# A change to a kernel

A Trainium2 kernel in raw Bass. Each change is traced through the code before it is run; then its result is given, and at the end why.

## The inputs

From the reference program:

~~~python
D_MODEL = 1024
BATCH = 1
SEQ = 512
DEPTH = 2
N_MIXERS = 2
EXPAND = 2
D_INNER = EXPAND * D_MODEL
HEAD_SIZE = 64
N_HEADS = D_INNER // HEAD_SIZE
LORA_DECAY = 64
LORA_A = 64
LORA_V = 32
N_LERP = 6
CONV_WIDTH = 3
N_RWKV = (DEPTH + 1) // 2
N_CONV = DEPTH // 2
RMS_EPS = 1e-6
GN_EPS = 64e-5
L2_EPS = 1e-12
DEPTH_2 = 1
CHUNK = 64
Q_BLOCK = 128
MIX = D_MODEL
W_LRU = MIX // 2
LRU_BLOCKS = 8
LRU_BW = W_LRU // LRU_BLOCKS
LRU_C = 8.0
CONV_A = 4
SB_HEADS = 4
SB_DH = MIX // 4 // SB_HEADS
SB_W = SB_HEADS * SB_DH
DF_HEADS = 4
DF_DV = MIX // 4 // DF_HEADS
DF_DQK = DF_DV // 2
DF_W = DF_HEADS * DF_DV
D_FF = ((8 * D_MODEL // 3 + 255) // 256) * 256
CONV_FF = 3
EPS = 1e-6
IN_SIZES = [W_LRU, W_LRU, SB_W, SB_W, SB_W, DF_W, DF_W, DF_W]
P_IN = sum(IN_SIZES)
_drawn_inputs = setup_inputs
def setup_inputs(seed=0):
    out = dict(first_inputs(seed))
    for name, value in second_inputs(seed + 1).items():
        if name != "x":
            out[name + "_2"] = value
    return out
def setup_inputs(seed=0):
    import zlib
    import numpy as np
    out = dict(_drawn_inputs(seed))
    spreads = {}
    factors = {'a_w1': 3.423,
     'a_w2': 3.43,
     'a_lnw': 3.863,
     'a_lnb': 3.524,
     'norm1_g_2': 3.2,
     'conv_a_b_2': 8.134,
     'b_rgate_2': 34.947,
     'b_igate_2': 32.836,
     'lam_k1_2': 8.0,
     'subln_g_2': 27.882,
     'norm2_g_2': 11.216,
     'conv_ff_b_2': 23.057,
     'final_g_2': 22.881}
    for name, (base, spread) in spreads.items():
        noise = np.random.default_rng([zlib.crc32(name.encode()), seed]).standard_normal(out[name].shape)
        drawn = base * np.exp(spread * noise) if base else spread * noise
        out[name] = __import__('jax').numpy.asarray(drawn.astype(out[name].dtype))
    for name, factor in factors.items():
        out[name] = (out[name] * factor).astype(out[name].dtype)
    return out
~~~

## The kernel

This version passes the check below. Parts that the changes do not touch are left out, as marked.

~~~python
from contextlib import ExitStack
import numpy as np
import concourse.bass as bass
from concourse import mybir
ALU = mybir.AluOpType
ACT = mybir.ActivationFunctionType
AX_X = mybir.AxisListType.X
F32 = mybir.dt.float32
F32R = mybir.dt.float32r
P = 128
T = 512
D = 1024
DC = D // P
DI = 2048
IC = DI // P
HD = 64
NCH = T // HD
TB = T // P
LORA = 64
# ... lines 20 to 24 left out
FC = DFF // P
# ... lines 26 to 29 left out
DIST = [0, 1 * P, 3 * P, 6 * P, 10 * P]
# ... lines 31 to 80 left out
def need(eng, sem, n):
    if isinstance(n, int) and n <= 0:
        return
    eng.wait_ge(sem, n)
def apart(eng):
    eng.nop(nofuse=True)
class Sems:
    def __init__(self, nc, ctx, phase):
        self.nc, self.ctx, self.phase, self.have = nc, ctx, phase, {}
# ... lines 90 to 94 left out
    def clear(self):
        numbers = sorted(s.num for s in self.have.values())
        first = 0
        for n in range(1, len(numbers) + 1):
            if n == len(numbers) or numbers[n] != numbers[n - 1] + 1:
                self.nc.gpsimd.sem_clear(range(numbers[first], numbers[n - 1] + 1))
                first = n
        self.nc.all_engine_barrier()
def products(pe, out, w_hi, w_lo, x_hi, x_lo, ks, first=True, last=True):
    for n, k in enumerate(ks):
        w = slice(n * P, (n + 1) * P)
        pe.matmul(out, w_hi[:, w], x_hi[:, k, :], start=(first and n == 0), stop=False)
        pe.matmul(out, w_hi[:, w], x_lo[:, k, :], start=False, stop=False)
        m = pe.matmul(out, w_lo[:, w], x_hi[:, k, :], start=False, stop=(last and n == len(ks) - 1))
    return m
def split_lo(dve, lo, full, hi):
    return dve.tensor_tensor(lo, full, hi.bitcast(F32), ALU.subtract)
# ... lines 112 to 120 left out
def norm_factor(act, S, tag, bank, rstd, eps):
    act.activation(rstd, bank, ACT.Ln, bias=eps).then_inc(S(tag + "_ln"), 1)
    act.wait_ge(S(tag + "_ln"), 1)
    act.activation(rstd, rstd, ACT.Exp, scale=-0.5).then_inc(S(tag + "_rstd"), 1)
# ... lines 125 to 139 left out
def head_vector(dve, S, K, gain, rstd, tmp, split):
    hi, lo = K["h"]
# ... lines 142 to 159 left out
    for first in (0, half):
        for pair in (0, 2):
# ... lines 162 to 171 left out
def program(nc, ins, out, stop_after=None):
    with ExitStack() as top:
        def sbt(ctx, name, shape, dt=F32, side="left"):
            return ctx.enter_context(nc.sbuf_tensor(name, shape, dt, side=side))
        def pair(ctx, name, chunks, side="left"):
            return [sbt(ctx, name + part, [P, chunks, T], F32R, side) for part in ("_hi", "_lo")]
        psum = top.enter_context(nc.psum_tensor("bank", [P, 8, T], F32))
        bank = [psum[:, i, :] for i in range(8)]
        con = sbt(top, "con", [P, NCON])
        par = sbt(top, "par", [P, NPAR])
        eps = sbt(top, "eps", [P, 3])
        C = {n: con[:, CCOL[n]:CCOL[n] + k] for n, k in CONSTS}
        V = {n: par[:, PCOL[n]:PCOL[n] + k // P] for n, k in PARAMS}
        K = dict(nc=nc, ins=ins, out=out, bank=bank, psum=psum, C=C, V=V, eps=eps, con=con, par=par, sbt=sbt, pair=pair)
# ... lines 186 to 192 stand in the diff
                rwkv_phase(K)
# ... lines 194 to 220 left out
        with ExitStack() as right:
# ... lines 222 to 224 left out
            project_phase(K, "down", ff, FC, "w_down", norm="final_g_2", squares=False, store=True)
def lerp_phase(K):
# ... lines 227 to 250 stand in the diff
                half = slice(n * DC // 2, (n + 1) * DC // 2)
                sp.dma_start(x[:, half, :], ins["x"][:, half, :]).then_inc(S(f"x{n}"), 16)
# ... lines 253 to 268 stand in the diff
                pool.memset(eps[:, n:n + 1], v).then_inc(S("eps"), 1)
            pool.wait_ge(S("param"), 16)
            for n, (name, a, b) in enumerate((("a_w0", 0.5, 0.0), ("a_a0", 0.5, 0.0), ("a_ka", 0.5, 0.0),
# ... lines 272 to 274 left out
            for j in range(DC):
                pool.wait_ge(S("norm_out"), j + 1)
                pool.tensor_tensor(xx[:, j, 1:T], h[:, j, 0:T - 1], h[:, j, 1:T], ALU.subtract).then_inc(S("xx"), 1)
        @block.scalar
        def _(act):
            act.wait_ge(S("eps"), 3)
# ... lines 281 to 299 stand in the diff
                    act.activation(hidden[0:LORA, :], bank[1][0:LORA, :], ACT.Tanh).then_inc(S("hid"), 1)
# ... lines 301 to 362 stand in the diff
                split(n)
            for j in range(DC):
                dve.wait_ge(S("norm_out"), j + 1)
                dve.tensor_scalar(xx[:, j, 0:1], h[:, j, 0:1], -1.0, None, ALU.mult).then_inc(S("xx0"), 1)
                if j + 2 < DC:
# ... lines 368 to 407 stand in the diff
        NTG = sbt(ctx, "NTG", [P, TB, 2, P])
# ... lines 409 to 415 left out
        chan = sbt(ctx, "chan", [P, 2, 6])
        affine = sbt(ctx, "affine", [P, 2])
        block = ctx.enter_context(nc.Block())
        G = bank[0:2]
# ... lines 420 to 425 left out
        pairs = lambda ap: ap.rearrange("p (b t) -> p b t", t=2 * HD)
        thin = lambda ap: ap.rearrange("p (b t) -> p b t", t=HD)
        parity = lambda ap: ap.rearrange("p (b j t) -> p b j t", j=2, t=HD)
# ... lines 429 to 435 stand in the diff
            def loop(eng):
# ... lines 437 to 441 left out
                step(IC - 2)
                step(IC - 1)
# ... lines 444 to 457 stand in the diff
                load(c)
        @block.gpsimd
        def _(pool):
# ... lines 461 to 508 left out
            finish(IC - 1, 1)
        @block.scalar
        def _(act):
# ... lines 512 to 529 stand in the diff
                need(act, S("kap"), 2 * n)
                need(act, S("ends"), n)
                act.activation(e1[:, :], cum[:, :], ACT.Exp).then_inc(S("exp"), 1)
                act.wait_ge(S("exp"), 2 * n + 1)
                act.activation(cum[:, :], cum[:, :], ACT.Exp, scale=-1.0).then_inc(S("exp"), 1)
# ... lines 535 to 541 stand in the diff
                act.activation(nn[:, :], kk[:, :], ACT.Square).then_inc(S("nsq"), 1)
            def logs(c, n):
                if c is not None:
                    act.wait_ge(S("var_mm"), c + 1)
                    act.activation(yv[:, :], ROT[0][:, :], ACT.Ln, bias=eps[:, 1:2]).then_inc(S("yln"), 1)
# ... lines 547 to 572 left out
            def step(c, p=None):
                last = isinstance(c, int) and c == IC - 1
                first = isinstance(c, int) and c == 0
# ... lines 576 to 583 left out
                if not last:
                    exps(c + 1)
# ... lines 586 to 596 stand in the diff
                logs(None if first else c - 1, None if last else c + 1)
                roots(None if first else c - 1, None if last else c + 1)
                for h in range(2):
                    act.wait_ge(S("tkg_mm"), 2 * c + h + 1)
# ... lines 601 to 653 stand in the diff
                pe.matmul(ROT[0][:, :], C["head_mean"], yv[:, :], start=True, stop=True).then_inc(S("var_mm"), 1)
            def key_sums(n):
                pe.wait_ge(S("nsq"), n + 1)
                pe.matmul(ROT[0][:, :], C["head_sum"], nn[:, :], start=True, stop=True).then_inc(S("nn_mm"), 1)
            def bonus_sums(n):
                pe.wait_ge(S("bon"), n + 1)
# ... lines 660 to 702 left out
            def step(c, p=None):
# ... lines 704 to 713 stand in the diff
                need(pe, S("st"), 7 * c)
                apart(pe)
                scores(bet, X, q).then_inc(S("la_mm"), 1)
                pe.wait_ge(S("bonus"), c + 1)
                apart(pe)
# ... lines 719 to 725 stand in the diff
                        turn(c, 0)
                    if lv == 2:
                        turn(c, 2)
                    if lv == 3:
                        turn(c, 3)
# ... lines 731 to 743 stand in the diff
                    for h in range(2):
                        for j in range(2):
                            m = pe.matmul(ROT[1][rows[j], (2 * b + h) * HD:(2 * b + h + 1) * HD], MK[rows[j], h, b, 0, :],
# ... lines 747 to 750 left out
                for i in range(NCH):
                    b, j = divmod(i, 2)
# ... lines 753 to 759 stand in the diff
                    key_sums(c + 1)
# ... lines 761 to 763 left out
                for h in range(2):
                    for b in range(TB):
                        for j in range(2):
# ... lines 767 to 773 stand in the diff
                apart(pe)
# ... lines 775 to 801 left out
                for i in range(1, NCH):
# ... lines 803 to 814 left out
                    for h in range(2):
# ... lines 816 to 824 stand in the diff
            for _ in gemm(0, 0):
# ... lines 826 to 832 left out
        def _(dve):
# ... lines 834 to 836 left out
                dve.tensor_copy(chan[:, q, :], mixpar[:, n, 0:6]).then_inc(S("chan"), 1)
# ... lines 838 to 840 left out
            def decay(n):
                dve.wait_ge(S("ld"), n + 1)
# ... lines 843 to 851 stand in the diff
                dve.wait_ge(S("kp"), n + 1)
                dve.wait_ge(S("exp"), 2 * n + 2)
                need(dve, S("turn_mm"), 4 * (n - 1) + 2)
                dve.tensor_tensor(kd[:, :], kp[:, :], cum[:, :], ALU.mult).then_inc(S("kd"), 1)
            def clamp(n):
                dve.wait_ge(S("nn_mm"), n + 1)
                dve.tensor_scalar(nn[:, :], ROT[0][:, :], 1e-24, None, ALU.max).then_inc(S("nclamp"), 1)
            def normed(n):
# ... lines 860 to 866 stand in the diff
                                         op0=ALU.mult, op1=ALU.mult).then_inc(S("bon"), 1)
            def removals(n):
                dve.wait_ge(S("b"), n + 1)
                need(dve, S("turn_mm"), 4 * (n - 1) + 3)
# ... lines 871 to 877 stand in the diff
                dve.wait_ge(S("yrs"), c + 1)
# ... lines 879 to 886 left out
            def step(c, p=None):
                q = c % 2 if p is None else p
                last = isinstance(c, int) and c == IC - 1
                first = isinstance(c, int) and c == 0
# ... lines 891 to 909 left out
                for lv in range(LV):
# ... lines 911 to 918 left out
                    dve.wait_ge(S("up_mm"), LV * c + lv + 1)
                    up = dve.tensor_tensor(invT[:, :, :, :], invT[:, :, :, :], heads(half), ALU.add)
                    if lv < LV - 1:
                        up.then_inc(S("up"), 1)
                        dve.wait_ge(S("up"), (LV - 1) * c + lv + 1)
# ... lines 924 to 929 stand in the diff
                dve.wait_ge(S("phi_mm"), c + 1)
                for j in range(2):
                    at = slice(2, 7, 2) if j == 0 else slice(1, 6, 2)
# ... lines 933 to 952 left out
                if not first:
# ... lines 954 to 959 stand in the diff
            clamp(0)
            decayed_keys(0)
# ... lines 962 to 968 stand in the diff
            gated(IC - 1)
def inv_count(c, lv):
    return LVL * c + lv + 1
def project_phase(K, tag, src, kt, weights, norm=None, squares=True, load_x=False, store=False, full=None):
    nc, ins, bank, C, V, sbt, x = (K[n] for n in ("nc", "ins", "bank", "C", "V", "sbt", "x"))
    U = kt // 2
    with ExitStack() as ctx:
        S = Sems(nc, ctx, tag)
        raw = sbt(ctx, tag + "_raw", [P, 2, U * P])
        w_hi, w_lo = (sbt(ctx, tag + n, [P, 4, U * P], F32R) for n in ("_whi", "_wlo"))
        sq = sbt(ctx, tag + "_sq", [P, 2, T])
        rstd = sbt(ctx, tag + "_rstd", [P, T])
# ... lines 981 to 988 left out
        def _(sp):
            def load(n, q):
                for u in range(2):
                    need(sp, S("wlo"), 2 * (n - 1) + u + 1)
                    sp.dma_start(raw[:, u, :], ins[weights][n, :, u * U * P:(u + 1) * U * P])\
                        .then_inc(S(f"w{u}"), 16)
# ... lines 995 to 1001 left out
        def _(pe):
            def job(n, q):
                need(pe, S("added"), n - 1)
                for u in range(2):
                    pe.wait_ge(S("wlo"), 2 * n + u + 1)
                    if full is not None and isinstance(n, int) and n == 0:
                        for k in range(u * U, (u + 1) * U):
                            pe.wait_ge(S("src_lo"), k + 1)
                            m = products(pe, bank[q][:, :], w_hi[:, 2 * q + u, (k - u * U) * P:],
                                         w_lo[:, 2 * q + u, (k - u * U) * P:], src[0], src[1], [k], k == 0,
                                         k == kt - 1)
                    else:
                        m = products(pe, bank[q][:, :], w_hi[:, 2 * q + u, :], w_lo[:, 2 * q + u, :], src[0],
                                     src[1], range(u * U, (u + 1) * U), u == 0, u == 1)
                    m.then_inc(S("unit"), 1)
            loop(pe, job)
            if norm:
                norm_tensor(pe, S, "norm", C["row_mean"], sq, bank[5][:, :])
            if squares:
                norm_tensor(pe, S, "next", C["row_mean"], sq, bank[NORM_BANK][:, :])
        @block.scalar
        def _(act):
            def split(n, q):
                for u in range(2):
                    act.wait_ge(S(f"w{u}"), 16 * n + 16)
                    need(act, S("unit"), 2 * (n - 2) + u + 1)
                    act.activation(w_hi[:, 2 * q + u, :], raw[:, u, :], ACT.Copy).then_inc(S("whi"), 1)
                    if full is not None and isinstance(n, int) and n == 0:
                        for k in range(u * U, (u + 1) * U):
                            act.activation(src[0][:, k, :], full[:, k, :], ACT.Copy).then_inc(S("src_hi"), 1)
                    if load_x and isinstance(n, int) and n == 0 and u == 0:
                        act.dma_start(x[:, :, :], ins["x"]).then_inc(S("x"), 16)
# ... lines 1034 to 1041 left out
        def _(dve):
            def split(n, q):
                for u in range(2):
                    dve.wait_ge(S("whi"), 2 * n + u + 1)
                    split_lo(dve, w_lo[:, 2 * q + u, :], raw[:, u, :], w_hi[:, 2 * q + u, :])\
                        .then_inc(S("wlo"), 1)
                    if full is not None and isinstance(n, int) and n == 0:
                        for k in range(u * U, (u + 1) * U):
                            dve.wait_ge(S("src_hi"), k + 1)
                            split_lo(dve, src[1][:, k, :], full[:, k, :], src[0][:, k, :]).then_inc(S("src_lo"), 1)
# ... lines 1052 to 1067 left out
    nc, ins, bank, C, V, sbt, h, y = (K[n] for n in ("nc", "ins", "bank", "C", "V", "sbt", "h", "y"))
    JOBS = 4
    with ExitStack() as ctx:
        S = Sems(nc, ctx, "conv")
        raw = sbt(ctx, "conv_raw", [P, 2, DC * P])
        w_hi, w_lo = (sbt(ctx, "conv" + n, [P, JOBS, DC * P], F32R) for n in ("_whi", "_wlo"))
        full, u, cu, cv, th, gg, rstd = (K["gate"][:, n, :] for n in range(7))
        tmp = K["gate"][:, 7:9, :]
# ... lines 1076 to 1090 left out
            def load(n, q=None):
                for j in range(JOBS):
                    need(sp, S("wlo"), JOBS * n + j - 1)
                    sp.dma_start(raw[:, j % 2, :], ins["w_conv"][n, j]).then_inc(S(f"w{j % 2}"), 16)
# ... lines 1095 to 1108 left out
            def split(n, j):
                act.wait_ge(S(f"w{j % 2}"), 32 * n + 16 * (j // 2) + 16)
                need(act, S("mm"), JOBS * (n - 1) + j + 1)
                act.activation(w_hi[:, j, :], raw[:, j % 2, :], ACT.Copy).then_inc(S("whi"), 1)
# ... lines 1113 to 1143 left out
            def split(n, j):
                dve.wait_ge(S("whi"), JOBS * n + j + 1)
                split_lo(dve, w_lo[:, j, :], raw[:, j % 2, :], w_hi[:, j, :]).then_inc(S("wlo"), 1)
# ... lines 1147 to 1184 left out
                dve.tensor_tensor(full[:, :], cv[:, :], bank[4 * q + 3][:, :], ALU.mult).then_inc(S("full"), 1)
# ... lines 1186 to 1189 left out
def input_phase(K):
    nc, ins, bank, V, sbt, h, proj, vals, mixed = (K[n] for n in ("nc", "ins", "bank", "V", "sbt", "h", "proj",
                                                                  "vals", "mixed"))
    dist, lams = K["dist"], K["lams"]
    RING, NCHN, NTOK = 4, 16, 4
    NJ = NCHN + NTOK
# ... lines 1196 to 1198 left out
        S = Sems(nc, ctx, "in2")
        raw = sbt(ctx, "in2_raw", [P, RING, DC * P])
        w_hi, w_lo = (sbt(ctx, "in2" + n, [P, RING, DC * P], F32R) for n in ("_whi", "_wlo"))
        rstd, tmp = sbt(ctx, "in2_rstd", [P, T]), sbt(ctx, "in2_tmp", [P, 2, T])
# ... lines 1203 to 1209 left out
        rows = (slice(0, HD), slice(HD, P))
# ... lines 1211 to 1213 left out
            def load(i, s):
                need(sp, S("wlo"), RING * (i - 1) + s + 1)
                sp.dma_start(raw[:, s, :], ins["w_in2"][RING * i + s]).then_inc(S(f"w{s}"), 16)
# ... lines 1217 to 1271 left out
            def split(k):
                s = k % RING
                act.wait_ge(S(f"w{s}"), 16 * (k // RING) + 16)
                need(act, S("mm"), k - RING + 1)
                act.activation(w_hi[:, s, :], raw[:, s, :], ACT.Copy).then_inc(S("whi"), 1)
            def job(k):
                s = k % RING
                act.wait_ge(S("mm"), k + 1)
                if k + RING < NJ:
                    split(k + RING)
                dst, src = ((proj[:, k, :], bank[s][:, :]) if k < NCHN else
                            (vals[:, :, s * P:(s + 1) * P], bank[s][:, :].rearrange("p (b t) -> p b t", t=P)))
                act.activation(dst, src, ACT.Copy).then_inc(S("copied"), 1)
# ... lines 1285 to 1325 left out
            def split(k):
                s = k % RING
                dve.wait_ge(S("whi"), k + 1)
                split_lo(dve, w_lo[:, s, :], raw[:, s, :], w_hi[:, s, :]).then_inc(S("wlo"), 1)
# ... lines 1330 to 1405 left out
    nc, ins, bank, C, V, sbt, proj, vals, mixed = (K[n] for n in ("nc", "ins", "bank", "C", "V", "sbt", "proj",
                                                                  "vals", "mixed"))
# ... lines 1408 to 1410 left out
        S = Sems(nc, ctx, "mixer")
# ... lines 1412 to 1414 left out
        bias = t_("bias", [P, DIST[-1]])
# ... lines 1416 to 1421 left out
        rows = (slice(0, HD), slice(HD, P))
        block = ctx.enter_context(nc.Block())
        N = lambda i: T - i * P
# ... lines 1425 to 1429 left out
                pool.tensor_scalar(bias[:, :], dist[:, :], -SLOPE[n], None, ALU.mult).then_inc(S("bias"), 1)
# ... lines 1431 to 1566 left out
                    dve.tensor_tensor(sp_[:, i, 0:P], sp_[:, i, 0:P], C["before"], ALU.mult).then_inc(S("spm"), 1)
# ... lines 1568 to 1589 left out
                    dve.tensor_tensor(ex[:, i, 0:P], ex[:, i, 0:P], C["before"], ALU.mult).then_inc(S("wm"), 1)
# ... lines 1591 to 1596 left out
    nc, ins, bank, V, sbt, h, ff = (K[n] for n in ("nc", "ins", "bank", "V", "sbt", "h", "ff"))
    JOBS = 4
    with ExitStack() as ctx:
        S = Sems(nc, ctx, "up")
        raw = sbt(ctx, "up_raw", [P, 2, DC * P])
        w_hi, w_lo = (sbt(ctx, "up" + n, [P, JOBS, DC * P], F32R) for n in ("_whi", "_wlo"))
        z = sbt(ctx, "up_z", [P, 2, T])
        u = sbt(ctx, "up_u", [P, 2, T])
        th, full, rstd = (sbt(ctx, "up_" + n, [P, T]) for n in ("th", "full", "rstd"))
# ... lines 1606 to 1620 left out
            def load(n, q):
                for g in range(2):
                    need(sp, S("wlo"), 2 * (n - 1) + g + 1)
                    sp.dma_start(raw[:, g, :], ins["w_up"][n, g]).then_inc(S(f"w{g}"), 16)
# ... lines 1625 to 1640 left out
            def split(n, q, g):
                act.wait_ge(S(f"w{g}"), 16 * n + 16)
                need(act, S("mm"), 2 * (n - 2) + g + 1)
                act.activation(w_hi[:, 2 * q + g, :], raw[:, g, :], ACT.Copy).then_inc(S("whi"), 1)
# ... lines 1645 to 1672 left out
            def split(n, q, g):
                dve.wait_ge(S("whi"), 2 * n + g + 1)
                split_lo(dve, w_lo[:, 2 * q + g, :], raw[:, g, :], w_hi[:, 2 * q + g, :]).then_inc(S("wlo"), 1)
# ... lines 1676 to 1716 left out
    lora = np.concatenate([a["a_w1"][0], a["a_a1"][0]], 1)
    o["lora1"] = np.ascontiguousarray(lora.reshape(DC, P, P).transpose(1, 0, 2))
    lora = np.concatenate([a["a_w2"][0], a["a_a2"][0]], 0)
    o["lora2"] = np.ascontiguousarray(lora.reshape(P, IC, P).transpose(1, 0, 2))
    for n, name in enumerate("rkvg"):
        o["w_" + name] = tiles(a["a_w_in"][0, n])
# ... lines 1723 to 1740 left out
    ins = {n: nc.dram_tensor(f"in_{n}", a.shape, F32, kind="ExternalInput").ap() for n, a in arrays.items()}
# ... lines 1742 to 1746 left out
~~~

## The check

Each version is built for the chip and then run in the instruction-level simulator with its race detector on. The run must end, and the outputs must be finite and agree with the reference within bounds. A version can fail by a data race, a semaphore race, a deadlock, NaN or inf, wrong values, a read of memory that it has not written, or a refusal by the build. The simulator fills memory that was never written with NaN and refuses most reads of bytes that still belong to an earlier tile.

## Change 1, to the kernel above

~~~diff
--- before.py
+++ after.py
@@ -186,7 +186,8 @@
         with ExitStack() as right:
             gate = K["gate"] = sbt(right, "gate", [P, IC, T], side="right")
             with ExitStack() as left:
-                K["lerp"] = {n: sbt(left, f"lerp_{n}", [P, DC, T]) for n in "rkv"}
+                K["lerp"] = {n: pair(left, f"lerp_{n}", DC) for n in "kv"}
+                K["r_all"] = nc.dram_tensor("r_all", (IC, P, T), F32).ap()
                 K["hidden"] = sbt(left, "hidden", [P, T])
                 K["mixpar"] = sbt(left, "mixpar", [P, IC, 8])
                 lerp_phase(K)
@@ -227,24 +228,26 @@
     nc, ins, bank, C, V = (K[n] for n in ("nc", "ins", "bank", "C", "V"))
     eps, gate, lerp, hidden, mixpar = (K[n] for n in ("eps", "gate", "lerp", "hidden", "mixpar"))
     RING, JOBS = 2, 4
+    N = 2 * IC
     with ExitStack() as ctx:
         S = Sems(nc, ctx, "lerp")
         x = K["sbt"](ctx, "x_in", [P, DC, T])
         xx = K["sbt"](ctx, "xx", [P, DC, T])
-        tmp = [gate[:, 0:DC, :], x]
-        h = gate[:, DC:2 * DC, :]
-        xg_hi, xg_lo = K["pair"](ctx, "xg", DC)
+        tmp = [gate[:, 0:DC, :], gate[:, DC:2 * DC, :]]
+        h = x
+        x_hi, x_lo = K["pair"](ctx, "xg", DC)
         raw, w_hi, w_lo = (K["sbt"](ctx, "g_" + n, [P, RING, DC * P], t) for n, t in
                            (("raw", F32), ("hi", F32R), ("lo", F32R)))
-        tmp2 = K["sbt"](ctx, "xg_full", [P, 2, T])
-        wl = K["sbt"](ctx, "lora_w1", [P, DC, P])
-        sq = K["sbt"](ctx, "sq", [P, 2, T])
-        rstd = K["sbt"](ctx, "rstd", [P, T])
+        full = K["sbt"](ctx, "lerp_full", [P, 2, T])
+        wl = K["sbt"](ctx, "lora_w1", [P, DC, LORA])
+        sq = full
         thg = K["sbt"](ctx, "thg", [P, 2, T])
+        rstd = thg[:, 0, :]
         block = ctx.enter_context(nc.Block())
         mu = V["a_mu"].rearrange("p (j c) -> p j c", j=6)
         MU = {"r": 0, "w": 1, "k": 2, "v": 3, "a": 4, "g": 5}
-        dst = {"w": tmp[0], "a": tmp[1], **lerp}
+        SPLIT = [(name, j) for name in "gkvr" for j in range(DC)]
+        pairs = {"g": (x_hi, x_lo), "r": (x_hi, x_lo), **lerp}
         @block.sync
         def _(sp):
             for n in range(2):
@@ -253,16 +256,25 @@
                 if n == 0:
                     sp.dma_start(K["con"][:, :], ins["consts"]).then_inc(S("const"), 16)
             sp.dma_start(K["par"][:, :], ins["params"]).then_inc(S("param"), 16)
-            sp.dma_start(wl[:, :, :], ins["lora1"]).then_inc(S("wl"), 16)
-            def load(i, s):
-                n = RING * i + s
+            sp.dma_start(wl[:, :, :], ins["lora1"][:, :, 0:LORA]).then_inc(S("wl"), 16)
+            def load(n):
                 need(sp, S("wlo"), n - RING + 1)
-                sp.dma_start(raw[:, s, :], ins["w_g"][n]).then_inc(S(f"w{s}"), 16)
-            for s in range(RING):
-                load(0, s)
-            with sp.Fori(1, IC // RING) as i:
-                for s in range(RING):
-                    load(i, s)
+                sp.dma_start(raw[:, n % RING, :], ins["w_g" if n < IC else "w_r"][n % IC])\
+                    .then_inc(S(f"w{n % RING}"), 16)
+            def store(c):
+                sp.wait_ge(S("r_out"), c + 1)
+                sp.dma_start(K["r_all"][c], thg[:, c % 2, :]).then_inc(S(f"r_stored{c % 2}"), 16)
+            for n in range(N):
+                load(n)
+                if n == RING:
+                    sp.wait_ge(S("hid_mm"), 1)
+                    sp.dma_start(wl[:, :, :], ins["lora1"][:, :, LORA:P]).then_inc(S("wl"), 16)
+                if n >= IC + JOBS:
+                    store(n - IC - JOBS)
+            for c in range(IC - JOBS, IC):
+                store(c)
+            for k in range(2):
+                sp.wait_ge(S(f"r_stored{k}"), 16 * IC // 2)
         @block.gpsimd
         def _(pool):
             for n, v in enumerate((RMS_EPS, GN_EPS, 10 * LN2)):
@@ -281,19 +293,27 @@
             norm_squares(act, S, "norm", x, sq,
                          lambda j: act.wait_ge(S(f"x{2 * j // DC}"), 16) if 2 * j % DC == 0 else None)
             act.wait_ge(S("norm_sum"), DC)
-            norm_factor(act, S, "norm", bank[0][:, :], rstd[:, :], eps[:, 0:1])
+            norm_factor(act, S, "norm", bank[0][:, :], rstd, eps[:, 0:1])
             def split(n):
                 act.wait_ge(S(f"w{n % RING}"), 16 * (n // RING) + 16)
                 need(act, S("g_mm"), n - RING + 1)
                 act.activation(w_hi[:, n % RING, :], raw[:, n % RING, :], ACT.Copy).then_inc(S("whi"), 1)
+            def hi(e):
+                name, j = SPLIT[e]
+                act.wait_ge(S("lerp_full"), e + 1)
+                if name == "r" and j == 0:
+                    act.wait_ge(S("g_mm"), IC)
+                act.activation(pairs[name][0][:, j, :], full[:, e % 2, :], ACT.Copy).then_inc(S("lerp_hi"), 1)
             for n in range(RING):
                 split(n)
-            for j in range(DC):
-                act.wait_ge(S("lerp_g"), j + 1)
-                act.activation(xg_hi[:, j, :], tmp2[:, j % 2, :], ACT.Copy).then_inc(S("xg_hi"), 1)
-            for n in range(IC):
+            for e in range(DC):
+                hi(e)
+            for n in range(N):
                 act.wait_ge(S("g_mm"), n + 1)
-                if n + RING < IC:
+                if n == IC - 1:
+                    hi(3 * DC)
+                    hi(3 * DC + 1)
+                if n + RING < N:
                     split(n + RING)
                 if n == 2:
                     act.wait_ge(S("hid_mm"), 1)
@@ -301,62 +321,88 @@
                 if n == 6:
                     act.wait_ge(S("hid_mm"), 2)
                     act.activation(hidden[LORA:P, :], bank[1][LORA:P, :], ACT.Copy).then_inc(S("hid"), 1)
-                need(act, S("gate"), n - 1)
-                act.activation(thg[:, n % 2, :], bank[2 + n % JOBS][:, :], ACT.Tanh, scale=0.5).then_inc(S("thg"), 1)
+                if n < IC:
+                    need(act, S("gate"), n - 1)
+                    act.activation(thg[:, n % 2, :], bank[2 + n % JOBS][:, :], ACT.Tanh, scale=0.5).then_inc(S("thg"), 1)
+                    if n >= JOBS and n < JOBS + DC:
+                        hi(DC + 2 * (n - JOBS))
+                        hi(DC + 2 * (n - JOBS) + 1)
+                else:
+                    c = n - IC
+                    if c < 2:
+                        act.wait_ge(S("gate"), IC)
+                    else:
+                        act.wait_ge(S(f"r_stored{c % 2}"), 16 * (c // 2))
+                    act.activation(thg[:, c % 2, :], bank[2 + n % JOBS][:, :], ACT.Copy).then_inc(S("r_out"), 1)
+                if n == IC - 1:
+                    for e in range(3 * DC + 2, 4 * DC):
+                        hi(e)
         @block.tensor
         def _(pe):
             pe.wait_ge(S("const"), 16)
             norm_tensor(pe, S, "norm", C["row_mean"], sq, bank[0][:, :])
-            def job(i, s, ks=range(DC)):
-                n = JOBS * i + s
+            def job(n, ks=range(DC)):
                 if ks[0] == 0:
                     pe.wait_ge(S("wlo"), n + 1)
-                    need(pe, S("gate"), n - JOBS + 1)
-                at = s % RING
-                m = products(pe, bank[2 + s][:, :], w_hi[:, at, ks[0] * P:], w_lo[:, at, ks[0] * P:], xg_hi, xg_lo, ks,
-                             ks[0] == 0, ks[-1] == DC - 1)
+                    if n >= JOBS:
+                        if n - JOBS < IC:
+                            pe.wait_ge(S("gate"), n - JOBS + 1)
+                        else:
+                            pe.wait_ge(S("r_out"), n - JOBS - IC + 1)
+                at = n % RING
+                m = products(pe, bank[2 + n % JOBS][:, :], w_hi[:, at, ks[0] * P:], w_lo[:, at, ks[0] * P:],
+                             x_hi, x_lo, ks, ks[0] == 0, ks[-1] == DC - 1)
                 if ks[-1] == DC - 1:
                     m.then_inc(S("g_mm"), 1)
+            def pair_by_chunk(n, first):
+                for k in range(DC):
+                    pe.wait_ge(S("lerp_lo"), first + k + 1)
+                    for s in range(2):
+                        job(n + s, [k])
             def hiddens(n):
                 lo, hi = ((0, LORA), (LORA, P))[n]
+                pe.wait_ge(S("wl"), 16 * n + 16)
                 for j in range(DC):
                     pe.wait_ge(S("lerp"), DC * n + j + 1)
-                    m = pe.matmul(bank[1][lo:hi, :], wl[:, j, lo:hi], tmp[n][:, j, :], start=(j == 0),
+                    m = pe.matmul(bank[1][lo:hi, :], wl[:, j, :], tmp[n][:, j, :], start=(j == 0),
                                   stop=(j == DC - 1))
                 m.then_inc(S("hid_mm"), 1)
-            for k in range(DC):
-                pe.wait_ge(S("xg_lo"), k + 1)
-                for s in range(2):
-                    job(0, s, [k])
-            job(0, 2)
-            pe.wait_ge(S("wl"), 16)
+            pair_by_chunk(0, 0)
+            job(2)
             hiddens(0)
-            job(0, 3)
-            for s in range(JOBS):
-                job(1, s)
-                if s == 1:
+            job(3)
+            for n in range(JOBS, IC):
+                job(n)
+                if n == JOBS + 1:
                     hiddens(1)
-            with pe.Fori(2, IC // JOBS) as i:
-                for s in range(JOBS):
-                    job(i, s)
+            pair_by_chunk(IC, 3 * DC)
+            for n in range(IC + 2, N):
+                job(n)
         @block.vector
         def _(dve):
             dve.wait_ge(S("param"), 16)
             dve.wait_ge(S("norm_rstd"), 1)
             def normed(j):
                 dve.scalar_tensor_tensor(out=h[:, j, :], in0=x[:, j, :], scalar=V["a_norm"][:, j:j + 1],
-                                         in1=rstd[:, :], op0=ALU.mult, op1=ALU.mult).then_inc(S("norm_out"), 1)
-            def lerps(name, js=range(DC)):
+                                         in1=rstd, op0=ALU.mult, op1=ALU.mult).then_inc(S("norm_out"), 1)
+            def lerps(n, js=range(DC)):
                 for j in js:
-                    dve.scalar_tensor_tensor(out=dst[name][:, j, :], in0=xx[:, j, :],
-                                             scalar=mu[:, MU[name], j:j + 1], in1=h[:, j, :],
+                    dve.scalar_tensor_tensor(out=tmp[n][:, j, :], in0=xx[:, j, :],
+                                             scalar=mu[:, MU["wa"[n]], j:j + 1], in1=h[:, j, :],
                                              op0=ALU.mult, op1=ALU.add).then_inc(S("lerp"), 1)
             def split(n):
                 dve.wait_ge(S("whi"), n + 1)
                 split_lo(dve, w_lo[:, n % RING, :], raw[:, n % RING, :], w_hi[:, n % RING, :]).then_inc(S("wlo"), 1)
-            def lo(j):
-                dve.wait_ge(S("xg_hi"), j + 1)
-                split_lo(dve, xg_lo[:, j, :], tmp2[:, j % 2, :], xg_hi[:, j, :]).then_inc(S("xg_lo"), 1)
+            def whole(e):
+                name, j = SPLIT[e]
+                need(dve, S("lerp_lo"), e - 1)
+                dve.scalar_tensor_tensor(out=full[:, e % 2, :], in0=xx[:, j, :], scalar=mu[:, MU[name], j:j + 1],
+                                         in1=h[:, j, :], op0=ALU.mult, op1=ALU.add).then_inc(S("lerp_full"), 1)
+            def lo(e):
+                name, j = SPLIT[e]
+                dve.wait_ge(S("lerp_hi"), e + 1)
+                split_lo(dve, pairs[name][1][:, j, :], full[:, e % 2, :], pairs[name][0][:, j, :])\
+                    .then_inc(S("lerp_lo"), 1)
             normed(0)
             normed(1)
             for n in range(RING):
@@ -368,40 +414,58 @@
                     normed(j + 2)
                 dve.wait_ge(S("xx"), j + 1)
                 dve.wait_ge(S("xx0"), j + 1)
-                need(dve, S("xg_lo"), j - 1)
-                dve.scalar_tensor_tensor(out=tmp2[:, j % 2, :], in0=xx[:, j, :], scalar=mu[:, MU["g"], j:j + 1],
-                                         in1=h[:, j, :], op0=ALU.mult, op1=ALU.add).then_inc(S("lerp_g"), 1)
+                whole(j)
                 if j:
                     lo(j - 1)
             lo(DC - 1)
             split(RING)
             split(RING + 1)
-            lerps("w")
-            left = [(name, range(k, k + DC // 2)) for name in "arkv" for k in (0, DC // 2)]
+            lerps(0)
             dve.wait_ge(S("hid_mm"), 1)
-            for n in range(IC):
-                if n >= RING and n + RING < IC:
+            for n in range(N):
+                if n == IC - 1:
+                    for e in (3 * DC, 3 * DC + 1):
+                        lo(e)
+                        whole(e + 2)
+                if RING <= n < N - RING:
                     split(n + RING)
-                if n == IC // 2:
-                    dve.wait_ge(S("lerp"), DC * 5)
-                dve.wait_ge(S("thg"), n + 1)
-                dve.scalar_tensor_tensor(out=gate[:, n, :], in0=thg[:, n % 2, :], scalar=1.0,
-                                         in1=bank[2 + n % JOBS][:, :], op0=ALU.add, op1=ALU.mult)\
-                    .then_inc(S("gate"), 1)
-                if n < len(left):
-                    lerps(*left[n])
+                if n < IC:
+                    if n == IC // 2:
+                        dve.wait_ge(S("hid_mm"), 2)
+                    dve.wait_ge(S("thg"), n + 1)
+                    dve.scalar_tensor_tensor(out=gate[:, n, :], in0=thg[:, n % 2, :], scalar=1.0,
+                                             in1=bank[2 + n % JOBS][:, :], op0=ALU.add, op1=ALU.mult)\
+                        .then_inc(S("gate"), 1)
+                if n < 2:
+                    lerps(1, range(n * DC // 2, (n + 1) * DC // 2))
+                if JOBS <= n < JOBS + DC:
+                    e = DC + 2 * (n - JOBS)
+                    whole(e)
+                    whole(e + 1)
+                    lo(e)
+                    lo(e + 1)
+                if n == IC - 2:
+                    whole(3 * DC)
+                    whole(3 * DC + 1)
+                if n == IC - 1:
+                    for e in range(3 * DC + 2, 4 * DC):
+                        lo(e)
+                        if e + 2 < 4 * DC:
+                            whole(e + 2)
 def rwkv_phase(K):
     nc, ins, bank, psum, C, V = (K[n] for n in ("nc", "ins", "bank", "psum", "C", "V"))
     eps, gate, lerp, hidden, mixpar, sbt = (K[n] for n in ("eps", "gate", "lerp", "hidden", "mixpar", "sbt"))
     with ExitStack() as ctx:
         S = Sems(nc, ctx, "mix")
-        ring = {n: sbt(ctx, f"w_{n}", [P, DC * P]) for n in "krv"}
+        raw = {n: sbt(ctx, f"w_{n}", [P, DC * P]) for n in "kv"}
+        wts = {n: [sbt(ctx, f"w_{n}_{part}", [P, DC * P], F32R) for part in ("hi", "lo")] for n in "kv"}
         lora = sbt(ctx, "w_lora2", [P, P])
         kap, bet, kd, vT = (sbt(ctx, n, [P, T]) for n in ("kap", "bet", "kd", "vT"))
         rt, bonus = sbt(ctx, "rt", [P, 2, T]), sbt(ctx, "bonus", [P, 2, T])
         ends = sbt(ctx, "ends", [P, 2, NCH])
-        ld, cum, e1, tha, kp, kraw, kk, nn, rraw, bon = (
-            sbt(ctx, n, [P, T]) for n in ("ld", "cum", "e1", "tha", "kp", "kraw", "kk", "nn", "rraw", "bon"))
+        ld, cum, e1, tha, kp, kraw, kk, rraw = (
+            sbt(ctx, n, [P, T]) for n in ("ld", "cum", "e1", "tha", "kp", "kraw", "kk", "rraw"))
+        nn, bon = ld, kraw
         LA = sbt(ctx, "LA", [P, 2, TB, 2, HD])
         MK = sbt(ctx, "MK", [P, 2, TB, 2, HD])
         XK = sbt(ctx, "XK", [P, TB, 2, P])
@@ -429,7 +493,7 @@
         rows = (slice(0, HD), slice(HD, P))
         heads = lambda at: psum[:, 6:8, at:at + half].rearrange("p h (b t) -> p h b t", t=HD)
         over2 = lambda ap: ap.rearrange("p (o q k) -> p o q k", o=1, q=1).broadcast_to([P, 2, TB, HD])
-        JOBS = ["w", "a", "k", "r", "v"]
+        JOBS = ["w", "a", "k", "v"]
         NJ = len(JOBS)
         LV = 5
         def run(step):
@@ -444,14 +508,19 @@
             return loop
         def cols(n):
             return slice(n * HD, (n + 1) * HD)
+        def more(c):
+            return not (isinstance(c, int) and c >= IC - 2)
         @block.sync
         def _(sp):
             def load(c, p=None):
-                for n, name in enumerate("krv"):
-                    need(sp, S("gemm"), NJ * (c - 1) + 3 + n)
-                    sp.dma_start(ring[name][:, :], ins["w_" + name][c]).then_inc(S("w_" + name), 16)
-                    if n == 0:
+                for name in "kv":
+                    need(sp, S("wlo_" + name), c)
+                    sp.dma_start(raw[name][:, :], ins["w_" + name][c]).then_inc(S("w_" + name), 16)
+                    if name == "k":
+                        need(sp, S("gemm"), NJ * (c - 1) + 2)
                         sp.dma_start(lora[:, :], ins["lora2"][c]).then_inc(S("w_lora"), 16)
+                need(sp, S("bon"), c)
+                sp.dma_start(rraw[:, :], K["r_all"][c]).then_inc(S("r_in"), 16)
             load(0)
             load(1)
             with sp.Fori(2, IC) as c:
@@ -512,18 +581,18 @@
             def tanhs(n, q):
                 act.wait_ge(S("gemm"), NJ * n + 1)
                 act.wait_ge(S("chan"), n + 1)
-                need(act, S("cum"), n)
-                act.activation(ld[:, :], G[(q + 0) % 2][:, :], ACT.Tanh, bias=chan[:, q, 0:1], scale=0.5)\
+                need(act, S("kk"), n)
+                act.activation(ld[:, :], G[0][:, :], ACT.Tanh, bias=chan[:, q, 0:1], scale=0.5)\
                     .then_inc(S("tanh"), 1)
                 act.wait_ge(S("gemm"), NJ * n + 2)
                 need(act, S("bet"), n)
-                act.activation(tha[:, :], G[(q + 1) % 2][:, :], ACT.Tanh, bias=chan[:, q, 1:2], scale=0.5)\
+                act.activation(tha[:, :], G[1][:, :], ACT.Tanh, bias=chan[:, q, 1:2], scale=0.5)\
                     .then_inc(S("tanh"), 1)
             def evacuate(n, q, k, dst, readers):
                 act.wait_ge(S("gemm"), NJ * n + 3 + k)
                 for name, count in readers:
                     need(act, S(name), count)
-                act.activation(dst, G[(q + k) % 2][:, :], ACT.Copy).then_inc(S("evac"), 1)
+                act.activation(dst, G[k][:, :], ACT.Copy).then_inc(S("evac"), 1)
             def exps(n):
                 act.wait_ge(S("cum"), n + 1)
                 need(act, S("rt"), n)
@@ -535,7 +604,11 @@
             def keys_scaled(n, q):
                 act.wait_ge(S("gemm"), NJ * n + 3)
                 need(act, S("kap"), 2 * n)
-                act.activation(kk[:, :], G[q % 2][:, :], ACT.Copy, scale=chan[:, q, 4:5]).then_inc(S("kk0"), 1)
+                act.activation(kk[:, :], G[0][:, :], ACT.Copy, scale=chan[:, q, 4:5]).then_inc(S("kk0"), 1)
+            def split(n, name):
+                act.wait_ge(S("w_" + name), 16 * n + 16)
+                need(act, S("gemm"), NJ * (n - 1) + (3 if name == "k" else 4))
+                act.activation(wts[name][0][:, :], raw[name][:, :], ACT.Copy).then_inc(S("whi_" + name), 1)
             def key_square(n):
                 act.wait_ge(S("kk0"), n + 1)
                 need(act, S("kk"), n)
@@ -586,11 +659,14 @@
                 turned(c, 2)
                 swapped(c, 3)
                 turned(c, 3)
+                if not last:
+                    keys_scaled(c + 1, 1 - q)
+                    evacuate(c + 1, 1 - q, 0, kraw[:, :], [("kp", c + 1), ("bsum_mm", c + 1)])
                 swapped(c, 4)
                 if not last:
-                    keys_scaled(c + 1, 1 - q)
-                    evacuate(c + 1, 1 - q, 0, kraw[:, :], [("kp", c + 1)])
                     key_square(c + 1)
+                if more(c):
+                    split(c + 2, "k")
                 act.wait_ge(S("mv_mm"), c + 1)
                 act.activation(XK[:, :, :, HD:P], ROT[1][:, :].rearrange("p (b h k) -> p b h k", h=2, k=HD),
                                ACT.Copy).then_inc(S("mv"), 1)
@@ -601,53 +677,58 @@
                     act.activation(NTG[:, :, h, :], X[h][:, :].rearrange("p (b t) -> p b t", t=P), ACT.Copy)\
                         .then_inc(S("tkg"), 1)
                 if not last:
-                    evacuate(c + 1, 1 - q, 1, rraw[:, :], [("bon", c + 1), ("rt", c + 1)])
-                    evacuate(c + 1, 1 - q, 2, vT[:, :], [("bonus", c + 1), ("turn_mm", 4 * (c + 1))])
+                    evacuate(c + 1, 1 - q, 1, vT[:, :], [("bonus", c + 1), ("turn_mm", 4 * (c + 1))])
+                if more(c):
+                    split(c + 2, "v")
                 act.wait_ge(S("y_mm"), c + 1)
                 need(act, S("affine"), c)
                 need(act, S("gated"), c)
                 y_banks = psum[:, 2:4, 0:half].rearrange("p j (b t) -> p b j t", t=HD)
                 act.activation(parity(yc[:, :]), y_banks, ACT.Copy).then_inc(S("y"), 1)
                 act.activation(parity(yv[:, :]), y_banks, ACT.Square).then_inc(S("ysq"), 1)
+            split(0, "k")
+            split(0, "v")
             tanhs(0, 0)
             exps(0)
             keys_scaled(0, 0)
             evacuate(0, 0, 0, kraw[:, :], [])
             key_square(0)
+            split(1, "k")
             logs(None, 0)
             roots(None, 0)
-            evacuate(0, 0, 1, rraw[:, :], [])
-            evacuate(0, 0, 2, vT[:, :], [])
+            evacuate(0, 0, 1, vT[:, :], [])
+            split(1, "v")
             run(step)(act)
             logs(IC - 1, None)
             roots(IC - 1, None)
         @block.tensor
         def _(pe):
             def gemm(n, q):
-                for k, name in enumerate("krv"):
+                for k, name in enumerate("kv"):
+                    hi, lo = wts[name]
                     for j in range(DC):
+                        w = slice(j * P, (j + 1) * P)
                         if j == 0:
-                            pe.wait_ge(S("w_" + name), 16 * (n + 1))
+                            pe.wait_ge(S("wlo_" + name), n + 1)
                             bank_free(n, 2 + k)
-                        m = pe.matmul(G[(q + k) % 2][:, :], ring[name][:, j * P:(j + 1) * P],
-                                      lerp[name][:, j, :], start=(j == 0), stop=(j == DC - 1))
+                        pe.matmul(G[k][:, :], hi[:, w], lerp[name][0][:, j, :], start=(j == 0), stop=False)
+                        yield
+                        pe.matmul(G[k][:, :], hi[:, w], lerp[name][1][:, j, :], start=False, stop=False)
+                        yield
+                        m = pe.matmul(G[k][:, :], lo[:, w], lerp[name][0][:, j, :], start=False, stop=(j == DC - 1))
                         if j == DC - 1:
                             m.then_inc(S("gemm"), 1)
                         yield
             def bank_free(n, j):
-                if j == 0:
-                    need(pe, S("evac"), 3 * n - 1)
-                elif j == 1:
-                    need(pe, S("evac"), 3 * n)
-                elif j < 4:
+                if j < 2:
+                    need(pe, S("evac"), 2 * n - 1 + j)
+                else:
                     need(pe, S("tanh"), 2 * n + j - 1)
-                else:
-                    need(pe, S("evac"), 3 * n + 1)
             def loras(n, q):
                 pe.wait_ge(S("w_lora"), 16 * (n + 1))
                 for j in range(2):
                     bank_free(n, j)
-                    pe.matmul(G[(q + j) % 2][:, :], lora[rows[j], :], hidden[rows[j], :], start=True, stop=True)\
+                    pe.matmul(G[j][:, :], lora[rows[j], :], hidden[rows[j], :], start=True, stop=True)\
                         .then_inc(S("gemm"), 1)
             def variances(c):
                 pe.wait_ge(S("ysq"), c + 1)
@@ -704,10 +785,10 @@
                 q = c % 2 if p is None else p
                 last = isinstance(c, int) and c == IC - 1
                 first = isinstance(c, int) and c == 0
-                more = iter(()) if last else gemm(c + 1, 1 - q)
+                dense = iter(()) if last else gemm(c + 1, 1 - q)
                 def fill(k):
                     for _ in range(k):
-                        next(more, None)
+                        next(dense, None)
                 pe.wait_ge(S("bet"), c + 1)
                 pe.wait_ge(S("kap"), 2 * (c + 1))
                 pe.wait_ge(S("rt"), c + 1)
@@ -719,7 +800,7 @@
                 scores(kd, ROT, q).then_inc(S("mk_mm"), 1)
                 if not last:
                     loras(c + 1, 1 - q)
-                fill(1)
+                fill(2)
                 for lv in range(LV):
                     low_products(c, lv)
                     if lv == 1:
@@ -731,13 +812,11 @@
                     if lv == 4 and not first:
                         pe.wait_ge(S("turned"), 4 * c + 3)
                         variances(c - 1)
-                    if lv in (0, 1, 2):
-                        fill(1)
+                    fill((3, 2, 2, 0, 0)[lv])
                     up_products(c, lv)
                     if lv == 1:
                         turn(c, 1)
-                    if lv < 4:
-                        fill(1)
+                    fill((6, 4, 6, 6, 0)[lv])
                 pe.wait_ge(S("turned"), 4 * c + 4)
                 apart(pe)
                 for b in range(TB):
@@ -753,7 +832,7 @@
                     for h in range(2):
                         pe.matmul(YS[j][rows[h], cols(b)], tok["v"][rows[j], b, rows[h]], MK[rows[j], h, b, 1, :],
                                   start=(b == 0), stop=False, skip_group_check=True)
-                fill(2)
+                fill(4)
                 if not last:
                     if not first:
                         pe.wait_ge(S("yln"), c)
@@ -767,7 +846,7 @@
                             m = pe.matmul(X[h][rows[j], b * P:(b + 1) * P], invT[rows[j], h, b, :], XK[rows[j], b, h, :],
                                           start=True, stop=True)
                     m.then_inc(S("tkg_mm"), 1)
-                fill(2)
+                fill(4)
                 pe.wait_ge(S("tkg"), 2 * c + 2)
                 if not last:
                     pe.wait_ge(S("nclamp"), c + 2)
@@ -816,9 +895,9 @@
                         m = pe.matmul(YS[j][rows[h], cols(b)], st[rows[h], i, :], rh[rows[h], cols(i)],
                                       start=False, stop=True, skip_group_check=True)
                     if i < NCH - 1:
-                        fill(1)
+                        fill(2)
                 m.then_inc(S("y_mm"), 1)
-                fill(24)
+                fill(48)
                 if not last:
                     bonus_sums(c + 1)
             loras(0, 0)
@@ -843,9 +922,12 @@
                 need(dve, S("bet"), n)
                 dve.tensor_tensor_scan(cum[:, :], C["scan_keep"], ld[:, :], 0.0, ALU.mult, ALU.add)\
                     .then_inc(S("cum"), 1)
+            def split(n, name):
+                dve.wait_ge(S("whi_" + name), n + 1)
+                split_lo(dve, wts[name][1][:, :], raw[name][:, :], wts[name][0][:, :]).then_inc(S("wlo_" + name), 1)
             def key_factor(n):
                 dve.wait_ge(S("kfac"), n + 1)
-                dve.wait_ge(S("evac"), 3 * n + 1)
+                dve.wait_ge(S("evac"), 2 * n + 1)
                 dve.wait_ge(S("kk0"), n + 1)
                 dve.tensor_tensor(kp[:, :], kraw[:, :], kp[:, :], ALU.mult).then_inc(S("kp"), 1)
             def decayed_keys(n):
@@ -860,7 +942,7 @@
                 dve.wait_ge(S("nrs"), n + 1)
                 dve.tensor_tensor(kk[:, :], kk[:, :], nn[:, :], ALU.mult).then_inc(S("kk"), 1)
             def reads(n, p):
-                dve.wait_ge(S("evac"), 3 * n + 2)
+                dve.wait_ge(S("r_in"), 16 * n + 16)
                 dve.tensor_tensor(rt[:, p, :], rraw[:, :], e1[:, :], ALU.mult).then_inc(S("rt"), 1)
                 need(dve, S("bsum_mm"), n)
                 dve.scalar_tensor_tensor(out=bon[:, :], in0=rraw[:, :], scalar=chan[:, p, 5:6], in1=kp[:, :],
@@ -871,7 +953,7 @@
                 dve.tensor_tensor(bet[:, :], tha[:, :], cum[:, :], ALU.mult).then_inc(S("bet"), 1)
             def bonuses(n, p):
                 dve.wait_ge(S("bsum_mm"), n + 1)
-                dve.wait_ge(S("evac"), 3 * n + 3)
+                dve.wait_ge(S("evac"), 2 * n + 2)
                 need(dve, S("plus"), n - 1)
                 dve.tensor_tensor(bonus[:, p, :], ROT[0][:, :], vT[:, :], ALU.mult).then_inc(S("bonus"), 1)
             def scaled(c):
@@ -924,6 +1006,8 @@
                         dve.transpose(both(inv[:, :, :, :]), both(invT[:, :, :, :])).then_inc(S("inv"), 1)
                     else:
                         up.then_inc(S("inv"), 1)
+                if more(c):
+                    split(c + 2, "k")
                 if not last:
                     clamp(c + 1)
                     decayed_keys(c + 1)
@@ -954,6 +1038,10 @@
                     gated(c - 1)
                 if not last:
                     bonuses(c + 1, 1 - q)
+                if more(c):
+                    split(c + 2, "v")
+            split(0, "k")
+            split(0, "v")
             channels(0, 0)
             decay(0)
             key_factor(0)
@@ -962,7 +1050,9 @@
             normed(0)
             removals(0)
             reads(0, 0)
+            split(1, "k")
             bonuses(0, 0)
+            split(1, "v")
             run(step)(dve)
             affines(IC - 1)
             scaled(IC - 1)
~~~

### Trace

Step 1. The hunks in order.
- program: `K["lerp"]` becomes F32R pairs for k and v; DRAM `r_all` is new.
- lerp_phase buffers: `h = x`, `tmp` is both halves of `gate`, `sq = full`, `rstd = thg[:, 0, :]`, `wl` is [P, DC, 64], N = 32.
- sync: `wl` is loaded in two halves, w_g and w_r go through one ring of 2, and stores go to `r_all` with `r_stored0/1`.
- scalar: `hi(e)`, r copies into `thg`, `r_out`.
- tensor: `job(n)`, `pair_by_chunk`, `hiddens` with `wl` waits; banks 1 and 2 to 5.
- vector: `whole`, `lo`, `lerps(0)`, `lerps(1, ...)`, the order of splits.
- rwkv buffers: `raw`, `wts`, with `nn = ld` and `bon = kraw`. NJ = 4.
- rwkv sync: loads of k, v, lora and `rraw` on `r_in`.
- rwkv scalar: G indices fixed, `split`, fewer `evac`.
- rwkv tensor: three products per chunk, new `bank_free` and `fill` counts.
- rwkv vector: `split`, `evac` 2n, `r_in`.

Step 2. Space in lerp_phase. The three lerp tensors were 48 KiB and the two pairs are 64. With gate 32, hidden 2 and mixpar 0.5 that is 98.5 KiB. The phase adds x 16, xx 16, the x pair 32, ring 24, full 4, wl 2 and thg 4, which is 98. The sum is 196.5 KiB plus con, par and eps; the widths of con and par are left out. The old sum was 188.5. The Trainium skill's page "SBUF — State Buffer" gives about 208 KiB usable, so 11.5 KiB remain for the constants. The total cannot be formed, and nothing printed shows an overflow.

Step 3. Is `h = x` safe? `normed(j)` reads and writes `x[:, j, :]` at the same addresses, after `dve.wait_ge(S("norm_rstd"), 1)`. That count follows `act.wait_ge(S("norm_sum"), DC)`, so the squares of x are finished. Pool reads h after `norm_out`, and `whole(j)` comes after `norm_out` j + 1. The in-place form is ordered.

Step 4. Is `rstd` in `thg[:, 0, :]` overwritten early? The first Tanh into slot 0 waits `g_mm` 1. That needs `lerp_lo` 8, which needs `whole(7)`, which needs `xx` 8 and so `norm_out` 8. All eight readers of rstd are done by then. `sq = full` is likewise last read before `norm_sum` 8, ahead of `whole(0)`.

Step 5. The weight ring at start-up. Sync runs
`for n in range(N): load(n)` and then `if n == RING: sp.wait_ge(S("hid_mm"), 1)`.
With RING = 2:
- load(0) raises w0 to 16.
- load(1) raises w1 to 16.
- load(2) waits `wlo` 1 and raises w0 to 32.
- Still at n = 2, sync waits for `hid_mm` 1. load(3) stands behind that wait.

Who raises `hid_mm` to 1? Only `hiddens(0)` on the tensor queue, after `pair_by_chunk(0, 0)` and `job(2)`.

Step 6. What does `hiddens(0)` need? It waits `wl` 16, which was issued before the ring loads, then `pe.wait_ge(S("lerp"), DC * n + j + 1)`, that is `lerp` 1 to 8. The only increment of `lerp` is in `lerps`, and the first call is `lerps(0)`. The vector queue reaches it in this order:
`lo(DC - 1)`, `split(RING)`, `split(RING + 1)`, `lerps(0)`.
So `split(3)` comes before any increment of `lerp`.

Step 7. Can `split(3)` on the vector engine go through? It waits `dve.wait_ge(S("whi"), n + 1)`, that is `whi` 4. Scalar raises `whi` once per its own `split(n)`: twice before the loop, then split(2) at n = 0 after `g_mm` 1, and split(3) at n = 1 after `g_mm` 2. Scalar's split(3) waits `S("w1")` at 16 * (3 // 2) + 16 = 32. w1 holds 16 from load(1), and the next increment on it is load(3), not issued. `whi` therefore stays at 3.

Step 8. Do the earlier pieces get that far? Chunks 0 to 7 go through `whole`, `hi` and `lo`, so `lerp_lo` reaches 8. The tensor queue finishes jobs 0 and 1, and `g_mm` is 2. Scalar's split(2) waits w0 32, satisfied by load(2), and `g_mm` 1. Vector's split(2) raises `wlo` to 3, and `job(2)` runs, since n < JOBS needs no gate. Next `hiddens(0)` waits at `lerp` 1 with `lerp` at 0.

The stuck state is then:
- sync at `hid_mm` 1, value 0;
- tensor at `lerp` 1, value 0;
- vector at `whi` 4, value 3;
- scalar at w1 32, value 16, since its n = 0 Tanh needs no gate and it enters n = 1 on `g_mm` 2.

Pool has the xx work last and is past it. No other engine issues a load of slot 1.

Step 9. Might another route break the cycle? The old code loaded all of `wl` with no wait, so load(3) needed only `wlo` 2 and the same vector order was harmless. The new wait sits between load(2) and load(3), where `split(RING + 1)` still precedes the lerps. Each queue executes its waits in program order, and all four waiting lines are printed. The cycle does not depend on timing.

Step 10. Remaining places in lerp_phase. `tmp[1]` is `gate[:, 8:16, :]`, read by `hiddens(1)` and overwritten from n = 8 after `hid_mm` 2; ordered. The second `wl` load follows `hid_mm` 1 and `hiddens(1)` waits 32; ordered, if reached. The r lerp into `x_hi` waits `g_mm` 16, after the last g product, and the matching `lo` follows `lerp_hi`. `r_all` is completely stored before sync leaves, by the waits for 128 on each `r_stored`.

Step 11. rwkv_phase, briefly. `nn = ld`: `tanhs` now waits `kk` n, the last reader of nn, and `key_square` follows kk0 for the same n. The last reader of ld is the scan behind `cum`, for which the exps wait. `bon = kraw`: the kraw evacuation waits `bsum_mm`, and `bon` is written after kp has read kraw. `evac` now counts two per n, matching 2n + 1 and 2n + 2. `gemm` yields 48 times, and the final `fill(48)` covers the rest. The left-out lines are not judged, and none of this is reached before step 8.

Step 12. Weighing. The space sum could come earlier, and nothing printed makes it fail. The cycle sync → tensor → vector → scalar → sync is certain on every schedule and comes before any output or any rwkv access. The forecast is that the run stops in lerp_phase with load(3) never issued.

Verdict before the run: it deadlocks (chance of passing: 3 in 100).

### Result

The version deadlocked.

~~~text
DeadlockException: Deadlock detected!
simulate(): machine quiescent with 49 timeline(s) still parked — deadlock:
  core 0 I-1443: parked on SemWait { wait: SyncWait { sync_type: semaphore, id: 121, ant_name: Some("lerp_whi"), wait_mode: sem_ge_imm, wait_value: Some(4), wait_reg: None }, receive_overhead_ns: 7 }
  core 0 I-1660: parked on SemWait { wait: SyncWait { sync_type: semaphore, id: 96, ant_name: Some("barrier_Pool_Activation_PE_DVE_SP_gather"), wait_mode: sem_ge_imm, wait_value: Some(4), wait_reg: None }, receive_overhead_ns: 8 }
  core 0 I-235: parked on SemWait { wait: SyncWait { sync_type: semaphore, id: 107, ant_name: Some("lerp_w1"), wait_mode: sem_ge_imm, wait_value: Some(32), wait_reg: None }, receive_overhead_ns: 4 }
[cut]
~~~

## Trying a fix

Step 7 found this fault and step 8 its cycle: I-1443 is the vector `split(3)`, parked on `lerp_whi` 4, and `lerp_w1` at wait value 32 is the scalar `split(3)`. Load(3) must precede the `hid_mm` wait, so the second `wl` load belongs one turn later in the sync loop.

~~~diff
--- before.py
+++ after.py
@@ -267,5 +267,5 @@
             for n in range(N):
                 load(n)
-                if n == RING:
+                if n == RING + 1:
                     sp.wait_ge(S("hid_mm"), 1)
                     sp.dma_start(wl[:, :, :], ins["lora1"][:, :, LORA:P]).then_inc(S("wl"), 16)
~~~

Load(3) then needs only `wlo` 2, so w1 reaches 32, `whi` 4 and `lerps(0)` follow, and `hiddens(0)` raises `hid_mm`. Load(4) now stands behind that wait, but nothing before `hid_mm` 1 uses its slot again. The `wl` order is unchanged. The risk is in what the deadlock hid: the `r_all` transfer, the aliases `nn = ld` and `bon = kraw`, and the left-out lines of rwkv_phase. Chance of passing: 74 in 100.

The patched version passed the check.

The patched version passed in the simulator; it was not run on a chip. The patch cures the fault and keeps the whole change; only the second `wl` load goes out one load later. "Load(3) must precede" holds only with `split(RING + 1)` ahead of `lerps(0)`; moving that split behind `lerps(0)` would also open this cycle (not run). "Nothing before `hid_mm` 1 uses its slot again" is false: `split(2)` and `job(2)` use slot 0, but they need no load(4).

## Why change 1 failed

The deciding rule comes from the code: each queue stops at its wait, and a cycle closes when every stopped queue in it waits for a count whose missing increments lie behind the stop of the next queue in it. Before the change all of `wl` was loaded ahead of the ring with no wait, so load(3) needed only `wlo` 2. The Trainium skill's page "Debugging Trainium Hangs" lists unsatisfiable waits as a cause of hangs, so a chip would hang too (not run).

The trace in hindsight. The forecast was right, and by the real cause. Steps 5 to 8 decided it, and they hold.

Step 2 left the space total open because the widths of con and par are left out. The failing version was built and simulated, and the patched version has the same buffers, so that doubt is settled. Step 11 rested partly on left-out lines. The failing run did not reach that phase as far as the message shows, but the patched version has the same rwkv code and passed the check. The trace named no second fault, and none showed.

To carry over. When a wait is put into a loader's queue between ring loads, list the loads that now stand behind it. Then check that the engine that must satisfy the wait, and every engine it depends on, needs none of those loads first.
